# A change to a kernel

A Trainium2 kernel in Tile. Each change is traced through the code before it is run; then its result is given, and at the end why.

## The inputs

From the reference program:

~~~python
D_MODEL = 1024
BATCH = 1
SEQ = 1024
DEPTH = 2
CHUNK = 64
N_MEM = 256
NORM_EPS = 1e-6
NEG_BIG = -1e30
GATE_CLIP = 60.0
MIX_WIDTH = D_MODEL
POOL_WIDTH = MIX_WIDTH // 2
POOL_WINDOWS = (2, 4, 8, 16)
POOL_GROUPS = len(POOL_WINDOWS)
POOL_GROUP_DIM = POOL_WIDTH // POOL_GROUPS
REC_WIDTH = MIX_WIDTH - POOL_WIDTH
REC_EXPAND = 128
REC_HEADS = REC_WIDTH // REC_EXPAND
REC_HEAD_DIM = REC_WIDTH // REC_HEADS
ATT_HEADS = 16
ATT_HEAD_DIM = MIX_WIDTH // ATT_HEADS
BAND_CHUNKS = 8
BAND = (BAND_CHUNKS + 1) * CHUNK
REL_CLIP = 256
MEM_HEADS = 4
MEM_HEAD_DIM = D_MODEL // MEM_HEADS
FF_DIM = 4 * D_MODEL
N_EVEN = (DEPTH + 1) // 2
N_ODD = DEPTH // 2
kernel_name = 'hybrid_pool_hgrn2_chunkattn_trunk'
_drawn_inputs = setup_inputs
def setup_inputs(seed: int = 0) -> dict:
    key = jax.random.key(seed)
    ks = jax.random.split(key, 20)
    f32 = jnp.float32
    def dense(k, shape):
        return jax.random.normal(k, shape, f32) * shape[-2] ** -0.5
    return {
        'x': jax.random.normal(ks[0], (BATCH, SEQ, D_MODEL), f32),
        'mem': jax.random.normal(ks[1], (BATCH, N_MEM, D_MODEL), f32),
        'norm_gains': 1.0 + 0.05 * jax.random.normal(ks[2], (DEPTH, 6, D_MODEL), f32),
        'mem_norm_gain': 1.0 + 0.05 * jax.random.normal(ks[3], (D_MODEL,), f32),
        'w_in_ab': dense(ks[4], (N_EVEN, D_MODEL, POOL_WIDTH + 4 * REC_WIDTH)),
        'pool_w': dense(ks[5], (N_EVEN, POOL_GROUPS, POOL_GROUP_DIM, POOL_GROUP_DIM)),
        'pool_scale': 1.0 + 0.1 * jax.random.normal(ks[6], (N_EVEN, POOL_WIDTH), f32),
        'rec_lb_logits': 0.1 * jax.random.normal(ks[7], (N_EVEN, REC_WIDTH), f32),
        'rec_out_gain': 1.0 + 0.05 * jax.random.normal(ks[8], (N_EVEN, REC_HEAD_DIM), f32),
        'w_out_ab': dense(ks[9], (N_EVEN, MIX_WIDTH, D_MODEL)),
        'w_qkv': dense(ks[10], (N_ODD, D_MODEL, 3 * MIX_WIDTH)),
        'rel_bias': 0.1 * jax.random.normal(ks[11], (N_ODD, ATT_HEADS, 2 * REL_CLIP + 1), f32),
        'w_o_att': dense(ks[12], (N_ODD, MIX_WIDTH, D_MODEL)),
        'w_mem_q': dense(ks[13], (DEPTH, D_MODEL, D_MODEL)),
        'w_mem_kv': dense(ks[14], (DEPTH, D_MODEL, 2 * D_MODEL)),
        'w_mem_o': dense(ks[15], (DEPTH, D_MODEL, D_MODEL)),
        'w_ff1': dense(ks[16], (DEPTH, D_MODEL, FF_DIM)),
        'w_ff2': dense(ks[17], (DEPTH, FF_DIM, D_MODEL)),
    }
def setup_inputs(seed=0):
    import zlib
    import numpy as np
    out = dict(_drawn_inputs(seed))
    spreads = {}
    factors = {'rec_out_gain': 2.802, 'rel_bias': 6.292}
    for name, (base, spread) in spreads.items():
        noise = np.random.default_rng([zlib.crc32(name.encode()), seed]).standard_normal(out[name].shape)
        drawn = base * np.exp(spread * noise) if base else spread * noise
        out[name] = __import__('jax').numpy.asarray(drawn.astype(out[name].dtype))
    for name, factor in factors.items():
        out[name] = (out[name] * factor).astype(out[name].dtype)
    return out
~~~

## The kernel

This version passes the check below. Parts that the changes do not touch are left out, as marked.

~~~python
from contextlib import ExitStack, contextmanager
import numpy as np
import concourse.bass as bass
import concourse.tile as tile
from concourse import mybir
F32 = mybir.dt.float32
F32R = mybir.dt.float32r
BF16 = mybir.dt.bfloat16
U8 = mybir.dt.uint8
AF = mybir.ActivationFunctionType
ALU = mybir.AluOpType
AX = mybir.AxisListType
PSUM = bass.MemoryType.PSUM
DRAM = bass.MemoryType.DRAM
P = 128
S = 1024
D = 1024
KC = D // P
NT = S // P
NMEM = 256
EPS = 1e-6
NEG = -1e30
MEM_FILL = (1, 1, 0, 2)
MEM_W = ("w", "w", "a", "a")
QKV_FLUSH = {4: 1, 6: 1, 8: 9}
QKV_FIRST = 9
QKV_AHEAD = 2
FILL_FIRST = (3, 3, 4, 3, 3, 4, 3, 4)
FILL = (2, 2, 2, 3, 2, 2, 2, 3)
FILL_LAST = (2, 2, 2, 2, 2, 3, 3, 3)
FILL_AT = {0: (), 1: (0, 1), 2: (1, 1), 3: (1, 1, 1), 4: (1, 1, 2)}
MEM_STEP = 52
Z_STEPS = range(56, 63)
W_STEPS = {62: {0: "a"}, 63: {1: "a", 2: "w"}}
class Trunk:
    def __init__(self, tc, ctx, a, out):
        self.tc, self.nc, self.a, self.out = tc, tc.nc, a, out
        nc = self.nc
        pool = lambda name, **k: ctx.enter_context(tc.tile_pool(name=name, **k))
# ... lines 40 to 47 left out
        self.pending = []
# ... lines 49 to 53 left out
        self.s2 = pool("s2", bufs=2, space=PSUM)
# ... lines 55 to 57 left out
        self.ident = self.cp.tile([P, P], F32, name="ident")
        self.neghalf = self.cp.tile([P, 16], F32, name="neghalf")
        nc.gpsimd.memset(self.neghalf, -0.5)
    def nm(self, s):
        self.n += 1
        return f"{s}{self.n}"
    def phase(self, **tags):
        if self.actx is not None:
            self.actx.close()
        self.actx = ExitStack()
        self.n += 1
        self.actp = self.actx.enter_context(self.tc.tile_pool(name=f"ph{self.n}", bufs=1, reuse_waits="tile"))
        self.tags = tags
    def act(self, tag, shape=(P, D), dt=F32):
        if tag == "a":
            return self.ap.tile(list(shape), dt, tag="a", name=self.nm("a"))
        return self.actp.tile(list(shape), dt, tag=tag, bufs=self.tags[tag], name=self.nm(tag))
    def h8(self, shape, dt=F32, nm="h"):
        return self.h8p.tile(list(shape), dt, tag="h8", name=self.nm(nm))
    def ko(self):
        if "ko" in self.tags:
            self.kn = not self.kn
            if self.kn:
                return self.act("ko", (P, 512))
        return self.kop.tile([P, 512], F32, tag="ko", name=self.nm("ko"))
    def st(self, w=8):
        return self.stp.tile([P, 8], F32, tag="st", name=self.nm("st"))[:, :w]
    def p1(self, pool, tag):
        return pool.tile([P, 512], F32, tag=tag, name=self.nm(tag))
    def p2(self):
        return self.s2.tile([P, 1024], F32, tag="s2", name=self.nm("s2"))
    def wraw(self, src, shape, early=False):
        raw = self.act("x", shape) if early else self.rawp.tile(list(shape), F32, tag="raw", name=self.nm("raw"))
        self.nc.sync.dma_start(raw, src)
        return raw
    def wsplit(self, src, shape, pool="w", lo="pool", raw=None):
        nc = self.nc
        raw = raw if raw is not None else self.wraw(src, shape)
        mk = lambda t: self.wp.tile(list(shape), F32R, tag="w", name=self.nm("w")) if t == "w" else self.act(t, shape, F32R)
        h, l = [mk(t) for t in ((pool, pool) if isinstance(pool, str) else pool)]
        nc.scalar.copy(h, raw)
        if lo == "pool":
            nc.gpsimd.tensor_tensor(l, raw, h, op=ALU.subtract)
        else:
            nc.vector.tensor_tensor(l, raw, h, op=ALU.subtract)
        return h, l
    def wf(self, W, c0, lo="pool", pool="w"):
        return self.wsplit(W[:, c0:c0 + P].rearrange("(k p) f -> p k f", p=P), (P, KC, P), pool, lo)
    def mm(self, *a, **k):
        self.lastpe = self.nc.tensor.matmul(*a, **k).ins
    def tr(self, out, in_):
        self.lastpe = self.nc.tensor.transpose(out, in_, self.ident).ins
    @contextmanager
    def piece(self):
        if self.pe_prev is None:
            yield
        else:
            with self.tc.issue_after(self.pe_prev):
                yield
        self.pe_prev = self.lastpe
    def flush(self, n=9):
        for _ in range(min(n, len(self.pending))):
            f = self.pending.pop(0)
            with self.piece():
                f()
    def mm3(self, ps, terms):
        n = len(terms)
        for i, ((sh, sl), (mh, ml)) in enumerate(terms):
            self.mm(ps, sh, mh, start=(i == 0), stop=False)
            self.mm(ps, sh, ml, start=False, stop=False)
            self.mm(ps, sl, mh, start=False, stop=(i == n - 1))
    def natural(self, t):
        off = t.offset + 3 * P - 1
        return t[..., :2 * P], bass.AP(t.tensor, off, [list(d) for d in t.ap[:-1]] + [[P, 2], [-1, P]])
    def split(self, hi, lo, src, scale=1.0):
        nc = self.nc
        if isinstance(scale, float) and scale == 1.0:
            nc.scalar.copy(hi, src)
            nc.vector.tensor_tensor(lo, src, hi, op=ALU.subtract)
        else:
            nc.scalar.activation(hi, src, AF.Copy, scale=scale)
            nc.vector.scalar_tensor_tensor(lo, src, scale, hi, op0=ALU.mult, op1=ALU.subtract)
    def new_hT(self):
        return [[[None, None], [None, None]], [[None, None], [None, None]]]
    def hT_half(self, hT, half, kqs=(0, 1), nm="hT"):
        for kq in kqs:
            for i in range(2):
                hT[half][kq][i] = self.h8([P, 4, 512], F32R, nm)
    def col(self, hT, tb, k):
        t = hT[tb // 4][k // 4]
        sl = slice((tb % 4) * P, (tb % 4) * P + P)
        return t[0][:, k % 4, sl], t[1][:, k % 4, sl]
    def mov(self, hT, half, k):
        t = hT[half][k // 4]
        return t[0][:, k % 4, :], t[1][:, k % 4, :]
    def bcast_row(self, row, tag="x"):
        g = self.act(tag)
        self.nc.sync.dma_start(g, row.partition_broadcast(P))
        return g
    def rstd(self, ss, n, w=1):
        nc = self.nc
        r = self.st(w)
        nc.gpsimd.tensor_scalar(r, ss, 1.0 / n, EPS, op0=ALU.mult, op1=ALU.add)
        nc.gpsimd.tensor_tensor(r, r, self.neghalf[:, :w], op=ALU.pow)
        return r
    def norm_row(self, x, tmp, g):
        ss = self.st(1)
        self.nc.scalar.activation(tmp, x, AF.Square, accum_out=ss)
        r = self.rstd(ss, D)
        self.nc.vector.scalar_tensor_tensor(tmp, x, r, g, op0=ALU.mult, op1=ALU.mult)
    def to_hT(self, h, hT, tb, back=False):
        half = tb // 4
        if tb % 4 == 0:
            self.hT_half(hT, half)
        sl = slice((tb % 4) * P, (tb % 4) * P + P)
        for kq in range(2):
            ps = self.p1(self.tp, "tp")
            for j in range(4):
                self.tr(ps[:, j * P:(j + 1) * P], h[:, (kq * 4 + j) * P:(kq * 4 + j + 1) * P])
            pv = ps.rearrange("p (j t) -> p j t", j=4)
            if back:
                pv = bass.AP(pv.tensor, pv.offset + P - 1, [list(pv.ap[0]), [P, 4], [-1, P]])
            self.split(hT[half][kq][0][:, :, sl], hT[half][kq][1][:, :, sl], pv)
    def load_x(self, xsrc, tb):
        x = self.act("x")
        self.nc.sync.dma_start(x, xsrc[tb * P:(tb + 1) * P, :])
        return x
    def resid(self, y, yg, h, x, tb, xdst, gpost, gpre, junk, eng):
        nc = self.nc
        ss = self.st(1)
        nc.scalar.activation(junk, y, AF.Square, accum_out=ss)
        eng.tensor_tensor(yg, y, gpost, op=ALU.mult)
        r = self.rstd(ss, D)
        nc.vector.scalar_tensor_tensor(x, yg, r, x, op0=ALU.mult, op1=ALU.add)
        nc.sync.dma_start(xdst[tb * P:(tb + 1) * P, :], x)
        if gpre is not None:
            self.norm_row(x, h, gpre)
    def finish(self, ps, y, x, tb, xdst, gpost):
# ... lines 196 to 199 left out
        for n, sl in enumerate(hs):
            nc.vector.tensor_tensor(y[:, sl], y[:, sl], ps[n], op=ALU.add)
            nc.scalar.activation(junk[:, sl], y[:, sl], AF.Square, accum_out=ss[n])
            nc.vector.tensor_tensor(y[:, sl], y[:, sl], gpost[:, sl], op=ALU.mult)
            nc.gpsimd.tensor_scalar(t, ss[n], 1.0 / D, t if n else EPS, op0=ALU.mult, op1=ALU.add)
        nc.gpsimd.tensor_tensor(t, t, self.neghalf[:, :1], op=ALU.pow)
        for n, sl in enumerate(hs):
            nc.vector.scalar_tensor_tensor(x[:, sl], y[:, sl], t, x[:, sl], op0=ALU.mult, op1=ALU.add)
            (nc.scalar if n else nc.sync).dma_start(xdst[tb * P:(tb + 1) * P, sl], x[:, sl])
    def early_w(self, W, k, lo="dve", pool="a"):
        self.pre_w[k] = self.wsplit(W[k * P:(k + 1) * P, :], (P, D), pool, lo)
    def out_mm(self, y, n, zT, tb, ws, k0, k1):
        sl = slice(n * 512, n * 512 + 512)
        for k in range(k0, k1):
            (zh, zl), (wh, wl) = self.col(zT, tb, k), ws[k]
            self.mm(y[:, sl], zh, wh[:, sl], start=(k == 0), stop=False)
            self.mm(y[:, sl], zh, wl[:, sl], start=False, stop=False)
            self.mm(y[:, sl], zl, wh[:, sl], start=False, stop=(k == KC - 1))
    def out_parts(self, zT, nk):
        for tb in range(2):
            y = self.p2()
            self.pre_y[tb] = y, nk
            for n in range(2):
                with self.piece():
                    self.out_mm(y, n, zT, tb, self.pre_w, 0, nk)
                yield
    def out_proj(self, zT, W, xsrc, xdst, gi, mid=(), sums=False):
        nc = self.nc
        if "x" not in self.tags:
            self.phase(x=5)
        ismid = not isinstance(mid, tuple)
        mid = iter(mid)
        ws = []
        src = lambda k: W[k * P:(k + 1) * P, :]
        pre, self.pre_w = self.pre_w, {}
        raws = {k: self.wraw(src(k), (P, D), True) for k in range(len(pre), min(KC, len(pre) + 5))}
        for _ in range(3):
            next(mid, None)
        for k in range(KC):
            if k in pre:
                ws.append(pre[k])
                continue
            pools = "a", "w" if k == KC - 1 and not pre else "a"
            lo = "pool" if k in ((5, 7) if ismid else (3, 5, 7)) else "dve"
            ws.append(self.wsplit(src(k), (P, D), pools, lo, raws.get(k)))
            next(mid, None)
        for _ in mid:
# ... lines 247 to 254 left out
        for tb in range(NT):
# ... lines 256 to 258 left out
            with self.piece():
                y, k0 = pre_y[tb] if tb in pre_y else (self.p2(), 0)
                for k in range(k0, KC) if sums and tb == NT - 1 else (None,):
                    for n in range(2):
                        self.out_mm(y, n, zT, tb, ws, *((k0, KC) if k is None else (k, k + 1)))
            yg = self.act("x")
            junk = self.kop.tile([P, D], BF16, tag="ko", name=self.nm("ko"))
            self.resid(y, yg, yg, x, tb, xdst, gpost, gpre, junk, nc.vector)
            late.append(lambda tb=tb, yg=yg: to(yg, hT, tb))
            if tb > lag:
                with self.piece():
                    late.pop(0)()
        self.pending = late
        return hT
    def z_split(self, z, zT, k, half):
        src = z[k // 2][:, k % 2, half * 512:half * 512 + 512]
        t = zT[half][k // 4]
        self.split(t[0][:, k % 4, :], t[1][:, k % 4, :], src)
    def proj_f(self, w, hT, half):
        ps = self.p1(self.pj, "pj")
        wh, wl = w
        self.mm3(ps, [((wh[:, k, :], wl[:, k, :]), self.mov(hT, half, k)) for k in range(KC)])
        return ps
    def proj_pieces(self, ps, w, hT, half):
        wh, wl = w
        for g in range(0, KC * 3, KC):
            with self.piece():
                for j in range(g, g + KC):
                    k, t = j // 3, j % 3
                    mh, ml = self.mov(hT, half, k)
                    self.mm(ps, wl[:, k, :] if t == 2 else wh[:, k, :], ml if t == 1 else mh, start=(j == 0), stop=(j == 3 * KC - 1))
            if g < 2 * KC:
                yield
    def first(self):
        nc, W = self.nc, self.a["w_in_ab"][0]
        xs, raws = {}, {}
        def load_w(kk):
            raws[kk] = self.wraw(W[kk * 2 * P:(kk + 1) * 2 * P, 1536:2048].rearrange("(k p) f -> p k f", p=P), (P, 2, 512), kk == 3)
        def load_x(tb):
            xs[tb] = self.load_x(self.a["x"], tb)
        zero = self.act("a", (P, 512), BF16)
        nc.vector.memset(zero, 0.0)
        ps = self.p1(self.pj, "pj")
# ... lines 302 to 309 left out
        v = [self.h8([P, 4, 512], F32, "v") for _ in range(2)]
        ws = None
        for tb in range(NT):
            if tb not in xs:
                load_x(tb)
            t = self.act("a")
            self.norm_row(xs[tb], t, g)
            self.to_hT(t, hT, tb, tb % 4 > 1)
            if tb == 0:
                ws = [self.wsplit(None, (P, 2, 512), "a", "dve", raws[kk]) for kk in range(4)]
            ps = self.p1(self.pj, "pj")
            self.mm3(ps, [(self.col(hT, tb, k), (ws[k // 2][0][:, k % 2, :], ws[k // 2][1][:, k % 2, :])) for k in range(KC)])
            nc.scalar.copy(v[tb // 4][:, tb % 4, :], ps)
        return hT, v
    def mem_prep(self):
        nc = self.nc
        g = self.bcast_row(self.a["mem_norm_gain"][0])
        self.memT = self.dp.tile([P, KC, NMEM], F32, name="memT")
        o = [self.act("a", (P, 4, NMEM)) for _ in range(2)]
        for mb in range(2):
# ... lines 330 to 332 left out
            self.norm_row(x, t, g)
            for kq in range(2):
                ps = self.p1(self.tp, "tp")
                for j in range(4):
                    self.tr(ps[:, j * P:(j + 1) * P], t[:, (kq * 4 + j) * P:(kq * 4 + j + 1) * P])
                nc.scalar.copy(o[kq][:, :, mb * P:(mb + 1) * P], ps.rearrange("p (j t) -> p j t", j=4))
        for kq in range(2):
            nc.sync.dma_start(self.memT[:, kq * 4:kq * 4 + 4, :], o[kq])
    def mem_T(self, tag):
        nc = self.nc
        mT = []
        self.mT = lambda k, sl: (mT[k // 4][0][:, k % 4, sl], mT[k // 4][1][:, k % 4, sl])
        for kq in range(2):
            raw = self.wraw(self.memT[:, kq * 4:kq * 4 + 4, :], (P, 4, NMEM))
            mT.append([self.act(tag, (P, 4, NMEM), F32R) for _ in range(2)])
            for j in range(4):
                self.split(mT[kq][0][:, j, :], mT[kq][1][:, j, :], raw[:, j, :])
                yield
    def mem_T8(self):
        nc = self.nc
        h, l = [self.h8([P, KC, NMEM], F32R, "mT") for _ in range(2)]
        for kq in range(2):
            raw = self.rawp.tile([P, 4, NMEM], F32, tag="raw", name=self.nm("raw"))
            sl = slice(kq * 4, kq * 4 + 4)
            nc.sync.dma_start(raw, self.memT[:, sl, :])
            self.split(h[:, sl, :], l[:, sl, :], raw)
        return lambda k, sl: (h[:, k, sl], l[:, k, sl])
    def mem_kv(self, l, mk, tag, lo="pool"):
        nc = self.nc
        W = self.a["w_mem_kv"][l]
        kd = self.dp.tile([P, KC, NMEM], F32, name=f"memk{l}")
        vd = self.dp.tile([P, 2, D], F32, name=f"memv{l}")
# ... lines 365 to 378 left out
        for n in range(2):
            c0 = D + n * 512
            ps = [self.p1(self.pj, "pj") for _ in range(2)]
            for kk in range(4):
                wh, wl = self.wsplit(W[kk * 256:(kk + 1) * 256, c0:c0 + 512].rearrange("(k p) f -> p k f", p=P), (P, 2, 512), "w", "pool" if l else "dve")
                with self.piece():
                    for m in range(2):
# ... lines 386 to 393 left out
            for m in range(2):
                o = self.act(tag, (P, 512)) if tag else self.ko()
                nc.scalar.copy(o, ps[m])
                nc.scalar.dma_start(vd[:, m, n * 512:(n + 1) * 512], o)
            yield
    def mem_attn(self, l, hT, Wo):
# ... lines 400 to 405 left out
        def qproj(h):
            w = [self.wf(Wq, (2 * h + i) * P, "dve" if (h, i) == (1, 0) else "pool") for i in range(2)]
            qs[h] = [[self.act("a", (P, S), F32R) for _ in range(2)] for _ in range(2)]
            for half in range(2):
                for i in range(2):
                    ps = self.p1(self.pj, "pj")
                    yield from self.proj_pieces(ps, w[i], hT, half)
                    sl = slice(half * 512, half * 512 + 512)
                    self.split(qs[h][i][0][:, sl], qs[h][i][1][:, sl], ps)
                    yield
# ... lines 416 to 439 left out
        def probsT(p):
            pT = [self.act("x", (P, 2, 512), F32R) for _ in range(2)]
            for mc in range(2):
                ps = self.p1(self.tp, "tp")
                with self.piece():
                    for j in range(4):
                        self.tr(ps[:, j * P:(j + 1) * P], p[:, j, mc * P:(mc + 1) * P])
                self.split(pT[0][:, mc, :], pT[1][:, mc, :], ps)
            return pT
        def values(h, half, pT):
            if half == 0 and h < 3:
                z[h] = self.h8([P, 2, S], F32, "z")
            for c in range(2):
# ... lines 453 to 456 left out
                if h < 3:
                    nc.scalar.copy(z[h][:, c, half * 512:half * 512 + 512], ps)
                else:
                    t = zT[half][1]
# ... lines 461 to 463 left out
        K = [self.wsplit(kd[:, kq * 4:kq * 4 + 4, :], (P, 4, NMEM), "a", "pool") for kq in range(2)]
        for _ in range(5):
            next(fill)
        self.flush()
        V = [self.wsplit(vd[:, m, :], (P, D), "a", "pool") for m in range(2)]
        for _ in fill:
# ... lines 470 to 474 left out
        for i, (h, half) in enumerate(steps):
            if i < 7:
                p[i + 1] = scores(*steps[i + 1])
            if i == 6:
                for k in range(len(MEM_W)):
                    self.early_w(Wo, k, "dve", MEM_W[k])
                fill = self.out_parts(zT, len(MEM_W))
            for _ in range(min(i + 1, 2) if i < 6 else MEM_FILL[2 * i - 12]):
                next(fill, None)
            pT = probsT(p.pop(i))
            for _ in range(4 if i < 6 else MEM_FILL[2 * i - 11]):
                next(fill, None)
# ... lines 487 to 489 left out
            if i == 5:
                for hf in range(2):
                    self.hT_half(zT, hf, nm="zT")
                for k in range(6):
                    self.z_split(z, zT, k, 0)
                    self.zlate.append(lambda k=k: self.z_split(z, zT, k, 1))
        for _ in fill:
            pass
        return zT
    def to_set(self, h, A, tb):
# ... lines 500 to 506 left out
        sl = slice(j * P, j * P + P)
        pv = []
        for kq in range(2):
            ps = self.p1(self.tp, "tp")
            for i in range(4):
                self.tr(ps[:, i * P:(i + 1) * P], h[:, (kq * 4 + i) * P:(kq * 4 + i + 1) * P])
            pv.append(ps.rearrange("p (k t) -> p k t", k=4))
        c = lambda n: [t[:, :, sl] for t in A[n]]
        if half == 0:
            for kq, n in enumerate(("11", "12")):
                self.split(*c(n), pv[kq])
            return
        t = self.act("a", (P, 2, 4, P))
        nc.scalar.copy(t[:, 0], pv[0])
        self.split(*c("22"), pv[1])
        nc.vector.tensor_tensor(t[:, 1], pv[1], t[:, 0], op=ALU.add)
        self.split(*c("s1"), t[:, 1])
        f3 = A["f3"][j // 2][:, j % 2]
        nc.vector.tensor_tensor(f3, c("11")[0], pv[0], op=ALU.subtract)
        nc.vector.tensor_tensor(f3, f3, c("11")[1], op=ALU.add)
    def end_set(self, A):
        nc = self.nc
        for n in ("s2", "s3"):
            A[n] = [self.h8([P, 4, 512], F32R, "S") for _ in range(2)]
        A["s4"] = [[self.act("a", (P, 2, 512), F32R) for _ in range(2)] for _ in range(2)]
        f2 = [self.act("a", (P, 2, 4, P)) for _ in range(2)]
        tok = [slice(j * P, j * P + P) for j in range(4)]
        c = lambda n, j: [t[:, :, tok[j]] for t in A[n]]
        f = lambda t, j: t[j // 2][:, j % 2]
        def less(x, n, t, j):
            nc.vector.tensor_tensor(x, c(n, j)[0], t, op=ALU.subtract)
            nc.vector.tensor_tensor(x, x, c(n, j)[1], op=ALU.add)
        for j in range(4):
            less(f(f2, j), "22", f(A["f3"], j), j)
            self.split(*c("s2", j), f(f2, j))
        for j in range(4):
            self.split(*c("s3", j), f(A["f3"], j))
        for j in range(4):
            t = f(f2, j)
            less(t, "12", t, j)
            for i in range(2):
                self.split(*[A["s4"][m][i][:, :, tok[j]] for m in range(2)], t[:, 2 * i:2 * i + 2])
    SEVEN = "11", "12", "s1", "s2", "s4", "s3", "22"
    def sevens(self, W, A, evac, seq, ahead=3):
        nc = self.nc
        raws, ws, tmp, cs, banks, two = {}, {}, {}, {}, {}, []
        def load(n):
            if n not in raws and 256 * n < W.shape[1]:
                raws[n] = [self.wraw(W[kq * 512:kq * 512 + 512, 256 * n:256 * n + 256].rearrange("(k p) f -> p k f", p=P),
                                     (P, 4, 256), kq == 1) for kq in range(2)]
        def weights(n, i):
            load(n)
            load(n + 1)
            b = [[r[:, :, m * P:m * P + P] for m in range(2)] for r in raws[n]]
            if i in (2, 3) and n not in tmp:
                t = self.act("a", (P, 2, 4, P))
                tmp[n] = t[:, 0], t[:, 1]
                nc.vector.tensor_tensor(t[:, 0], b[0][1], b[0][0], op=ALU.subtract)
            t1, t2 = tmp.get(n, (None, None))
            src, x, y = ((b[0][0],), (b[1][0],), (t1,), (t2, b[1][1], t1), (b[1][1],), (t1, b[1][1], b[0][1]),
                         (t2, b[1][0], t2))[i] + (None, None) * (i in (0, 1, 2, 4))
            if x is not None:
                nc.vector.tensor_tensor(src, x, y, op=ALU.subtract)
            w = self.wp.tile([P, 2, 4, P], F32R, tag="w", name=self.nm("w"))
            nc.scalar.copy(w[:, 0], src)
            nc.vector.tensor_tensor(w[:, 1], src, w[:, 0], op=ALU.subtract)
            ws[n, i] = w
        def product(n, i, ps, first):
            w, a = ws.pop((n, i)), self.SEVEN[i]
            with self.piece():
                for k in range(4):
                    mh, ml = [x[:, k, :] for x in A[a]] if a != "s4" else [x[k // 2][:, k % 2, :] for x in A[a]]
                    for g, (v, m) in enumerate(((0, mh), (0, ml), (1, mh))):
                        self.mm(ps, w[:, v, k, :], m, start=(first and k + g == 0), stop=(k + g == 5), skip_group_check=not first)
        def run(n, i):
            if i == 0:
                if not two:
                    s2 = self.p2()
                    two.extend([s2[:, 512:], s2[:, :512]])
                banks[n] = [two.pop(), None]
                cs[n] = self.act("a", (P, 2, 512))
            p, r = banks[n]
            if i == 1:
                p = self.p1(self.pj, "pj")
            if i == 2:
                r = banks[n][1] = self.p1(self.tp, "tp")
            ps = r if i in (2, 4) else p
            product(n, i, ps, i < 3)
            c0, c1 = cs[n][:, 0, :], cs[n][:, 1, :]
            if i in (0, 2):
                nc.scalar.copy(c0, ps)
            elif i == 3:
                nc.scalar.copy(c1, ps)
            else:
                evac(n, *{1: (0, 0, ps, c0), 4: (1, 0, ps, c1), 5: (1, 1, ps, c0), 6: (0, 1, ps, None)}[i])
        todo = [x for x in seq if not callable(x)]
        for x in todo[:ahead]:
            weights(*x)
        todo = todo[ahead:]
        for x in seq:
            if callable(x):
                x()
                continue
            if todo:
                weights(*todo.pop(0))
            run(*x)
    def ff(self, l, A, xsrc, xdst, gi):
        nc = self.nc
        W1, W2 = self.a["w_ff1"][l], self.a["w_ff2"][l]
        act_d = [self.dp.tile([P, S], F32, name=f"ffa{l}_{f}") for f in range(32)]
        o = {}
        def evac(n, i, j, ps, add):
            f = 2 * n + i
            if f not in o:
                o[f] = self.act("a", (P, S))
            t = o[f][:, j * 512:j * 512 + 512]
            if add is None:
                nc.scalar.activation(t, ps, AF.Relu)
                nc.scalar.activation(t, t, AF.Square)
                for i in range(2):
                    nc.scalar.dma_start(act_d[2 * n + i], o.pop(2 * n + i))
            else:
                nc.vector.tensor_tensor(t, ps, add, op=ALU.add)
                nc.vector.scalar_tensor_tensor(t, t, 0.0, t, op0=ALU.max, op1=ALU.mult)
        def ends():
            self.flush()
            self.end_set(A)
        seq = [(0, 0), (0, 1), lambda: self.flush(len(self.pending) - 1), (1, 0), (1, 1), lambda: self.flush(), (2, 0), (2, 1)]
        seq += [(0, 2), (1, 2), lambda: self.end_set(A), (0, 3), (1, 3), (2, 3), (0, 5), (1, 5), (0, 4), (0, 6), (1, 4), (1, 6)]
        seq += [(2, i) for i in (2, 5, 4, 6)]
        seq += [(n, i) for n in range(3, 16) for i in (0, 1, 3, 2, 5, 4, 6)]
        self.sevens(W1, A, evac, seq)
        sizes = [2] * 14 + [4]
        starts = [sum(sizes[:i]) for i in range(len(sizes))]
        nb = len(sizes)
        a = {}
        def act(f):
            raw = self.wraw(act_d[f], (P, S), f % 2 == 1 and f < 28)
            t = self.h8([P, 2, S], F32R, "ff")
            nc.scalar.copy(t[:, 0], raw)
            (nc.vector if f % 4 == 0 else nc.gpsimd).tensor_tensor(t[:, 1], raw, t[:, 0], op=ALU.subtract)
            return t[:, 0], t[:, 1]
        y = []
        gpost = gpre = None
        hTn = None
        late = []
        for b in range(nb):
            fs = range(starts[b], starts[b] + sizes[b])
            a = {f: act(f) for f in fs}
            w2 = {f: self.wsplit(W2[f * P:(f + 1) * P, :], (P, D), "a", "pool" if f % 4 == 0 else "dve") for f in fs}
            last = b == nb - 1
            if last:
                gpost = self.bcast_row(self.a["norm_gains"][gi])
                if gi + 1 < 12:
                    gpre = self.bcast_row(self.a["norm_gains"][gi + 1])
                    hTn = self.new_hT()
            for tb in range(NT):
                if b == 0 and tb % 2 == 0:
                    y.append(self.h8([P, 2, D], F32, "y"))
                if last:
                    x = self.load_x(xsrc, tb)
                tsl = slice(tb * P, tb * P + P)
                fin = last and gpre is None and tb == NT - 1
                ps = self.p2() if not fin else None
                ph = [ps[:, n * 512:n * 512 + 512] if ps is not None else self.p1(self.pj, "pj") for n in range(2)]
                with self.piece():
                    for n in range(2):
                        sl = slice(n * 512, n * 512 + 512)
                        self.mm3(ph[n], [((a[f][0][:, tsl], a[f][1][:, tsl]), (w2[f][0][:, sl], w2[f][1][:, sl])) for f in fs])
                yt = y[tb // 2][:, tb % 2, :]
                if fin:
                    self.finish(ph, yt, x, tb, xdst, gpost)
                    break
                if b == 0:
                    nc.scalar.copy(yt, ps)
                else:
                    nc.vector.tensor_tensor(yt, yt, ps, op=ALU.add)
                if last:
                    self.resid(yt, self.act("a"), yt, x, tb, xdst, gpost, gpre, ps, nc.gpsimd)
                    if hTn is not None:
                        late.append(lambda tb=tb, yt=yt: self.to_hT(yt, hTn, tb))
                        if tb >= 3:
                            with self.piece():
                                late.pop(0)()
        self.pending = late
        return hTn
    def even_consts(self):
        nc, a = self.nc, self.a
        c = lambda shape, nm, dt=F32: self.cp.tile(shape, dt, name=nm)
# ... lines 696 to 717 left out
        nc.scalar.activation(e, lg, AF.Exp)
        nc.vector.tensor_reduce(mx, e.unsqueeze(2), axis=AX.X, op=ALU.add)
        nc.vector.reciprocal(rs, mx)
        nc.vector.tensor_tensor(e, e, rs, op=ALU.mult)
        nc.vector.tensor_reduce(mx, e.unsqueeze(2), axis=AX.X, op=ALU.add)
        nc.vector.tensor_tensor(self.lb, mx, e, op=ALU.subtract)
        nc.vector.tensor_scalar(self.lb, self.lb, 0.0, 1.0, op0=ALU.max, op1=ALU.min)
        nc.vector.tensor_scalar(self.lb1, self.lb, -1.0, 1.0, op0=ALU.mult, op1=ALU.add)
    def even_mixer(self, hT, v):
        nc, a = self.nc, self.a
        W = a["w_in_ab"][0]
# ... lines 729 to 732 left out
        def pool_branch(g):
            w = self.wf(W, g * P)
            u = self.act("a", (P, S))
            for half in range(2):
                ps = self.proj_f(w, hT, half)
                s0, s1 = self.natural(ps[:, :])
                m = half * 512 + 256
                nc.scalar.copy(u[:, half * 512:m], s0)
                nc.scalar.copy(u[:, m:m + 256].rearrange("p (c t) -> p c t", c=2), s1)
            cur = u
            for i in range(g + 1):
                sh = 1 << i
                nx = self.act("x", (P, S))
                nc.vector.tensor_tensor(nx[:, sh:], cur[:, sh:], cur[:, :S - sh], op=ALU.add)
                nc.vector.tensor_copy(nx[:, :sh], cur[:, :sh])
                cur = nx
# ... lines 749 to 752 left out
            nc.vector.scalar_tensor_tensor(u[:, e:], cur[:, e:], 1.0 / win, u[:, e:], op0=ALU.mult, op1=ALU.subtract)
            pooled.append(u)
        o = [self.h8([P, 4, 512], F32, "o") for _ in range(2)]
        ssr = [self.st(8) for _ in range(4)]
        def fq(h):
# ... lines 758 to 764 left out
            nc.scalar.activation(fz, fz, AF.Sigmoid)
            nc.vector.scalar_tensor_tensor(fz, kk, self.lb[:, h:h + 1], fz, op0=ALU.mult, op1=ALU.add)
            nc.vector.tensor_scalar(kk, kk, self.lb1[:, h:h + 1], None, op0=ALU.mult)
            wq = self.wf(W, 512 + h * P)
            q = self.act("a", (P, S))
            for half in range(2):
                ps = self.proj_f(wq, hT, half)
                nc.scalar.copy(q[:, half * 512:half * 512 + 512], ps)
            return fz, kk, q
        def rec(h, fz, kk, q):
            A = self.act("a", (P, NT, P))
            T = self.act("a", (P, S))
            tot8 = self.st(8)
            H = NT // 2
            C = self.act("a", (P, S))
            def ap(t, off, *dims):
                v = t[:, :]
                return bass.AP(v.tensor, v.offset + off, [list(v.ap[0])] + [list(d) for d in dims])
            for hf in range(2):
                ps = self.p2()
                sl = slice(hf * 512, hf * 512 + 512)
                qk = self.act("x", (P, 2, 512), F32R)
                raw = self.act("x", (P, 512))
                nc.vector.tensor_tensor(raw, q[:, sl], kk[:, sl], op=ALU.mult)
                nc.scalar.copy(qk[:, 0], raw)
                nc.gpsimd.tensor_tensor(qk[:, 1], raw, qk[:, 0], op=ALU.subtract)
                for i in range(2):
# ... lines 792 to 796 left out
            for lev in range(7):
# ... lines 798 to 800 left out
                for hf in range(2):
                    o0, t0 = hf * 512, tin + hf * 2 * n
                    blk = [[2 * hh, n // 2], [1, hh]]
                    ps = self.p2()
                    both = (lev % 2) * 512 + hf * 256
                    nc.scalar.copy(C[:, both:both + 256].rearrange("p (n two h) -> p n two h", two=2, h=hh),
                                   ap(kk, o0, [2 * hh, 128 // hh], [256 + hh, 2], [1, hh]))
                    for c in range(2):
# ... lines 809 to 821 left out
            for b in range(2):
                ps = self.p1(self.tp, "tp")
                for j in range(4):
                    c = b * 4 + j
                    self.tr(ps[:, j * P:(j + 1) * P], kk[:, c * P:(c + 1) * P])
                nc.scalar.copy(kt[:, b * 4:b * 4 + 4, :], ps.rearrange("p (j d) -> p j d", j=4))
            st = fz.rearrange("p (c e) -> p c e", c=NT)
            vs = lambda c: v[c // 4][:, c % 4, h * P:(h + 1) * P]
            pu = self.p2()
            for c in range(NT - 1):
                self.mm(pu[:, c * P:c * P + P], kt[:, c, :], vs(c), start=True, stop=True)
            for c in range(NT - 1):
# ... lines 834 to 836 left out
                else:
                    nc.vector.scalar_tensor_tensor(st[:, c, :], st[:, c - 1, :], tot8[:, c:c + 1], pc, op0=ALU.mult, op1=ALU.add)
            for b in range(2):
                ps = self.p1(self.tp, "tp")
# ... lines 841 to 854 left out
        def gate(h):
            w = self.wf(W, 2048 + h * P)
            for half in range(2):
                if h % 2 == 0:
                    sg[half][h // 2] = self.act("a", (P, 2, 512))
                ps = self.proj_f(w, hT, half)
                nc.scalar.activation(sg[half][h // 2][:, h % 2, :], ps, AF.Silu)
        def rec_T(h):
            for half in range(2):
                ps = self.p1(self.tp, "tp")
                for j in range(4):
                    self.tr(ps[:, j * P:(j + 1) * P], o[half][:, j, h * P:(h + 1) * P])
                g = sg[half][h // 2][:, h % 2, :]
                nc.vector.scalar_tensor_tensor(g, ps, self.ogain[:, 0:1], g, op0=ALU.mult, op1=ALU.mult)
        def pool_out(g):
            for half in range(2):
                ps = self.p1(self.tp, "tp")
                u = pooled[g][:, half * 512:half * 512 + 512]
                self.mm(ps, self.pw[:, g, :], u, start=True, stop=True)
                nc.scalar.activation(u, ps, AF.Copy, scale=self.pscale[:, g:g + 1])
# ... lines 875 to 886 left out
        def zsplits(half):
            for g in range(4):
                t = zT[half][0]
                self.split(t[0][:, g, :], t[1][:, g, :], pooled[g][:, half * 512:half * 512 + 512])
            for hp in range(2):
                t = zT[half][1]
                s0, s1 = self.natural(sg[half][hp][:, :, :])
                self.split(*[t[i][:, 2 * hp:2 * hp + 2, :256] for i in range(2)], s0)
                self.split(*[t[i][:, 2 * hp:2 * hp + 2, 256:].rearrange("p k (c t) -> p k c t", c=2) for i in range(2)], s1)
# ... lines 896 to 899 left out
        def mid():
            for n in range(20):
                if n == 4:
                    zsplits(1)
                next(kv, None)
                yield
        return zT, mid()
    def bias_prep(self):
        nc = self.nc
        rb = self.act("x", (16, 513))
        nc.sync.dma_start(rb, self.a["rel_bias"][0])
        ext = self.act("x", (16, 640))
        nc.vector.tensor_copy(ext[:, :319], rb[:, 512:513].to_broadcast([16, 319]))
        v = rb[:, 512:513]
        rev = bass.AP(v.tensor, v.offset, [list(v.ap[0]), [-1, 321]])
        nc.vector.tensor_copy(ext[:, 319:640], rev)
        self.ext = self.dp.tile([16, 64, 640], F32, name="ext_d")
        nc.sync.dma_start(self.ext, ext.unsqueeze(1).to_broadcast([16, 64, 640]))
    def load_bias(self, h):
        nc = self.nc
        b = self.act("bias", (P, 640))
        e = self.ext[h]
        src = bass.AP(e.tensor, e.offset + 63, [[639, 64], [1, 576]])
        nc.gpsimd.memset(b[0:64, 576:640], NEG)
        nc.gpsimd.memset(b[64:128, 0:64], NEG)
        nc.sync.dma_start(b[0:64, 0:576], src)
        nc.sync.dma_start(b[64:128, 64:640], src)
        return b
    def odd_mixer(self, hT):
        nc, a = self.nc, self.a
        W = a["w_qkv"][0]
        self.phase(bias=2, p=4, qd=3, ko=1)
        z = [None] * 4
        def qkv_units():
            tiles = [(pr, i) for pr in range(8) for i in range(3)]
            ws = {}
            def need(n):
                if n < len(tiles) and tiles[n] not in ws:
                    pr, i = tiles[n]
                    ws[pr, i] = self.wf(W, i * D + pr * P, "dve" if n < 3 else "pool", "a" if n == 2 else "w")
                    shape = (P, S) if i < 2 else (P, 4, 2, P)
                    qkv.setdefault(pr, []).append([self.act("a", shape, F32R) for _ in range(2)])
            order = [(0, i, half) for half in range(2) for i in range(3)]
            order += [(pr, i, half) for pr in range(1, 8) for i in range(3) for half in range(2)]
            late = None
            for o, (pr, i, half) in enumerate(order):
                for q, j, _ in order[o:o + 2]:
                    need(q * 3 + j)
                w, t = ws[pr, i], qkv[pr][i]
                ps = self.p1(self.pj, "pj")
                it = self.proj_pieces(ps, w, hT, half)
# ... lines 951 to 956 left out
                if i == 0:
                    self.split(t[0][:, sl], t[1][:, sl], ps, scale=0.125)
                elif i == 1:
                    for hd in range(2):
                        own, oth = slice(hd * 64, hd * 64 + 64), slice(64 - hd * 64, 128 - hd * 64)
                        nc.scalar.copy(t[hd][own, sl], ps[own])
                        nc.vector.tensor_tensor(t[hd][oth, sl], ps[own], t[hd][own, sl], op=ALU.subtract)
                else:
                    vt = self.ko()
                    nc.scalar.copy(vt, ps)
                    def late(vt=vt, t=t[half]):
                        ps = self.p1(self.tp, "tp")
                        with self.piece():
                            for j in range(4):
                                self.tr(ps[:, j * P:(j + 1) * P], vt[:, j * P:(j + 1) * P])
                        pv = ps.rearrange("p (j f) -> p j f", j=4)
                        for par in range(2):
                            hi = t[:, :, par, par * 64:par * 64 + 64]
                            lo = t[:, :, par, 64 - par * 64:128 - par * 64]
                            self.split(hi, lo, pv[:, :, par * 64:par * 64 + 64])
                yield pr
            late()
        def twice(pr, mp, hd):
            ts = []
            for q in qkv[pr][0]:
                ts.append(self.act("qd", (P, 256), F32R))
                for r in range(2):
                    nc.gpsimd.tensor_scalar(ts[-1][r * 64:r * 64 + 64, :], q[hd * 64:hd * 64 + 64, mp * 256:mp * 256 + 256], 1.0, 1.0,
                                            op0=ALU.mult, op1=ALU.mult)
            return ts
        def scores(qd, pr, mp, hd):
            k = qkv[pr][1]
            out = []
            for m in (2 * mp, 2 * mp + 1):
                wd = min(640, 128 * m + 128)
                j0 = 640 - wd
                k0 = 128 * m - 512 + j0
                ps = self.p2()
                parts = [(0, 320), (320, 320)] if wd == 640 else [(0, wd)]
                ms = slice((m % 2) * P, (m % 2) * P + P)
# ... lines 997 to 1003 left out
                if wd == 640:
                    r3 = lambda t: t.rearrange("p (i j) -> p i j", i=2)
                    sv, pv, bv = r3(ps)[:, :, :320], r3(p), r3(bias[hd])
                else:
                    sv, pv, bv = ps[:, :wd], p[:, :wd], bias[hd][:, j0:]
                mn, sm, rc = self.st(1), self.st(1), self.st(1)
                nc.vector.tensor_tensor_reduce(out=pv, in0=sv, in1=bv, op0=ALU.add, op1=ALU.min, scale=-1.0, scalar=-NEG, accum_out=mn)
                nc.scalar.activation(p[:, :wd], p[:, :wd], AF.Exp, bias=mn, scale=-1.0, accum_out=sm)
                nc.vector.reciprocal(rc, sm)
                nc.gpsimd.tensor_scalar(p[:, :wd], p[:, :wd], rc, 1.0, op0=ALU.mult, op1=ALU.mult)
                out.append((p, k0 // P, m))
            return out
        def probsT(mp, pt, fill):
            cs = list(range(pt[0][1], 2 * mp + 2))
            pT = {}
            for g in range(0, len(cs), 2):
                tps = self.p1(self.tp, "tp")
                T = self.act("a", (P, 2, 2, 256), F32R)
                rng = []
                with self.piece():
                    for i, c in enumerate(cs[g:g + 2]):
                        has = [j for j in range(2) if pt[j][1] <= c <= pt[j][2]]
                        for j in has:
                            pc = (c - pt[j][1]) * P
                            self.tr(tps[:, i * 256 + j * P:i * 256 + (j + 1) * P], pt[j][0][:, pc:pc + P])
                        rng.append((i * 256 + has[0] * P, i * 256 + (has[-1] + 1) * P))
                        pT[c] = (T, i, has)
                if len(rng) == 2 and rng[0][1] == rng[1][0]:
                    rng = [(rng[0][0], rng[1][1])]
                fl = T.rearrange("p x i t -> p x (i t)")
# ... lines 1034 to 1037 left out
        def values(pr, mp, hd, pT):
            vt = qkv[pr][2]
            pp = slice(hd * 64, hd * 64 + 64)
            seq = sorted(pT, key=lambda c: -len(pT[c][2]))
            pv = self.p1(self.tp, "tp")
            with self.piece():
                for n, c in enumerate(seq):
                    T, i, has = pT[c]
                    sl = slice(has[0] * P, (has[-1] + 1) * P)
                    lh = vt[c // 4][:, c % 4, hd, :]
                    self.mm(pv[:, sl], lh, T[:, 0, i, sl], start=(n == 0), stop=False)
                    self.mm(pv[:, sl], lh, T[:, 1, i, sl], start=False, stop=(n == len(seq) - 1))
            other = slice(64 - hd * 64, 128 - hd * 64)
            ts = slice(mp * 256, (mp + 1) * 256)
            zz = z[pr // 2][pp, pr % 2, ts]
            nc.scalar.copy(zz, pv[other, :256])
            nc.vector.tensor_tensor(zz, zz, pv[pp, :256], op=ALU.add)
            if pr == 7 and hd == 1:
                t = zT[mp // 2][1]
# ... lines 1057 to 1061 left out
        for n in range(QKV_FIRST):
            next(unit)
            if n in QKV_FLUSH:
                self.flush(QKV_FLUSH[n])
        mem = mT = None
        def run_fill(n):
            nonlocal mem
            for _ in range(n):
                if next(unit, None) is None:
                    if mem is None:
                        for _ in mT:
                            pass
                        mem = self.mem_kv(1, self.mT, None)
                    next(mem, None)
        steps = [(pr, mp, hd) for pr in range(8) for mp in range(4) for hd in range(2)]
        bias = [self.load_bias(h) for h in range(2)]
        qd = {n: twice(*steps[n]) for n in range(2)}
        s = {0: scores(qd.pop(0), *steps[0])}
        pend = None
        run_fill(QKV_AHEAD)
        for i, (pr, mp, hd) in enumerate(steps):
            if mp == 0 and hd == 0 and pr % 2 == 0:
                z[pr // 2] = self.h8([P, 2, S], F32, "z")
            if i == min(Z_STEPS):
                for hf in range(2):
                    self.hT_half(zT, hf, nm="zT")
            if i + 1 < len(steps):
                if steps[i + 1][1:] == (0, 0):
                    bias = [self.load_bias(2 * pr + 2 + h) for h in range(2)]
                s[i + 1] = scores(qd.pop(i + 1), *steps[i + 1])
            if i == MEM_STEP:
                mT = self.mem_T("a")
            if mT:
                next(mT, None)
            if i + 2 < len(steps):
                qd[i + 2] = twice(*steps[i + 2])
            if pend:
# ... lines 1099 to 1101 left out
            def fill():
                if parts:
                    run_fill(parts.pop(0))
            if i in Z_STEPS:
                k = i - min(Z_STEPS)
                self.z_split(z, zT, k, 0)
                self.zlate.append(lambda k=k: self.z_split(z, zT, k, 1))
            for k, pool in W_STEPS.get(i, {}).items():
                self.early_w(a["w_o_att"][0], k, "dve", pool)
# ... lines 1111 to 1123 left out
    def run(self):
        a = self.a
        xs = [a["x"]] + [self.dp.tile([S, D], F32, name=f"xs{i}") for i in range(5)] + [self.out]
        self.kv_d = {}
        self.phase(x=5)
        hT, v = self.first()
        for l in range(2):
            i, mid = 3 * l, ()
            if l == 0:
                zT, mid = self.even_mixer(hT, v)
                Wo = a["w_out_ab"][0]
            else:
                zT = self.odd_mixer(hT)
                Wo = a["w_o_att"][0]
            hT = self.out_proj(zT, Wo, xs[i], xs[i + 1], l * 6 + 1, mid)
            zT = self.mem_attn(l, hT, a["w_mem_o"][l])
            hT = self.out_proj(zT, a["w_mem_o"][l], xs[i + 1], xs[i + 2], l * 6 + 3, sums=True)
            hT = self.ff(l, hT, xs[i + 2], xs[i + 3], l * 6 + 5)
def build(tc, args, out):
    with ExitStack() as ctx:
        t = Trunk(tc, ctx, args, out)
        t.run()
        t.actx.close()
def constants():
    ident = np.eye(P, dtype=np.float32)
    s = np.arange(P)[:, None]
    masks = np.zeros((P, 7, 2, 64), np.float32)
    for lev in range(7):
        h = 1 << lev
        for ab in range(2):
            cols = np.array([t for t in range(P) if (t // h) % 2 == 1 - ab])
            masks[:, lev, ab] = (s // (2 * h) == cols // (2 * h)) & ((s // h) % 2 == ab)
    masks = masks.reshape(P, 7, P)
    inv = np.broadcast_to((1.0 / np.arange(1, 17, dtype=np.float32)).astype(np.float32), (P, 16)).copy()
    return {"c_ident": ident, "c_masks": masks, "c_inv": inv}
_INS = ['x', 'mem', 'norm_gains', 'mem_norm_gain', 'w_in_ab', 'pool_w', 'pool_scale', 'rec_lb_logits',
        'rec_out_gain', 'w_out_ab', 'w_qkv', 'rel_bias', 'w_o_att', 'w_mem_q', 'w_mem_kv', 'w_mem_o',
        'w_ff1', 'w_ff2']
def kernel(**inputs):
# ... lines 1163 to 1172 left out
    for name, arr in host.items():
        arrays[f"in_{name}_dram"] = arr
        args[name] = nc.dram_tensor(f"in_{name}_dram", arr.shape, mybir.dt.from_np(arr.dtype), kind="ExternalInput").ap()
    out = nc.dram_tensor("out_0_dram", (S, D), F32, kind="ExternalOutput").ap()
# ... lines 1177 to 1181 left out
~~~

## The check

Each version is built for the chip and then run in the instruction-level simulator with its race detector on. The run must end, and the outputs must be finite and agree with the reference within bounds. A version can fail by a data race, a semaphore race, a deadlock, NaN or inf, wrong values, a read of memory that it has not written, or a refusal by the build. The simulator fills memory that was never written with NaN and refuses most reads of bytes that still belong to an earlier tile. Tile gives a tile its slot at its first write; tiles of one tag take their slots in the order in which the code first writes them, while other ready work may be reordered; a deadlock over slots is found when the kernel is built.

## Change 1, to the kernel above

~~~diff
--- before.py
+++ after.py
@@ -549,11 +549,11 @@
     SEVEN = "11", "12", "s1", "s2", "s4", "s3", "22"
     def sevens(self, W, A, evac, seq, ahead=3):
         nc = self.nc
-        raws, ws, tmp, cs, banks, two = {}, {}, {}, {}, {}, []
+        raws, ws, tmp, banks, two = {}, {}, {}, {}, []
         def load(n):
             if n not in raws and 256 * n < W.shape[1]:
                 raws[n] = [self.wraw(W[kq * 512:kq * 512 + 512, 256 * n:256 * n + 256].rearrange("(k p) f -> p k f", p=P),
-                                     (P, 4, 256), kq == 1) for kq in range(2)]
+                                     (P, 4, 256), kq == 1 or n == 3) for kq in range(2)]
         def weights(n, i):
             load(n)
             load(n + 1)
@@ -580,11 +580,9 @@
                         self.mm(ps, w[:, v, k, :], m, start=(first and k + g == 0), stop=(k + g == 5), skip_group_check=not first)
         def run(n, i):
             if i == 0:
-                if not two:
-                    s2 = self.p2()
-                    two.extend([s2[:, 512:], s2[:, :512]])
-                banks[n] = [two.pop(), None]
-                cs[n] = self.act("a", (P, 2, 512))
+                if n < 2:
+                    two.append(self.p2())
+                banks[n] = [two[n % 2][:, n // 2 % 2 * 512:n // 2 % 2 * 512 + 512], None]
             p, r = banks[n]
             if i == 1:
                 p = self.p1(self.pj, "pj")
@@ -592,13 +590,7 @@
                 r = banks[n][1] = self.p1(self.tp, "tp")
             ps = r if i in (2, 4) else p
             product(n, i, ps, i < 3)
-            c0, c1 = cs[n][:, 0, :], cs[n][:, 1, :]
-            if i in (0, 2):
-                nc.scalar.copy(c0, ps)
-            elif i == 3:
-                nc.scalar.copy(c1, ps)
-            else:
-                evac(n, *{1: (0, 0, ps, c0), 4: (1, 0, ps, c1), 5: (1, 1, ps, c0), 6: (0, 1, ps, None)}[i])
+            evac(n, i, ps)
         todo = [x for x in seq if not callable(x)]
         for x in todo[:ahead]:
             weights(*x)
@@ -615,26 +607,26 @@
         W1, W2 = self.a["w_ff1"][l], self.a["w_ff2"][l]
         act_d = [self.dp.tile([P, S], F32, name=f"ffa{l}_{f}") for f in range(32)]
         o = {}
-        def evac(n, i, j, ps, add):
-            f = 2 * n + i
-            if f not in o:
-                o[f] = self.act("a", (P, S))
-            t = o[f][:, j * 512:j * 512 + 512]
-            if add is None:
+        def evac(n, i, ps):
+            c, j = {0: (0, 1), 1: (0, 0), 2: (0, 1), 3: (1, 0), 4: (1, 0), 5: (1, 1), 6: (0, 1)}[i]
+            if (n, c) not in o:
+                o[n, c] = self.act("a", (P, 2, 512))
+            t = o[n, c][:, j, :]
+            if i in (0, 2, 3):
+                nc.scalar.copy(t, ps)
+            elif i == 6:
                 nc.scalar.activation(t, ps, AF.Relu)
                 nc.scalar.activation(t, t, AF.Square)
-                for i in range(2):
-                    nc.scalar.dma_start(act_d[2 * n + i], o.pop(2 * n + i))
+                for c in range(2):
+                    nc.scalar.dma_start(act_d[2 * n + c], o.pop((n, c)).rearrange("p j t -> p (j t)"))
             else:
-                nc.vector.tensor_tensor(t, ps, add, op=ALU.add)
+                nc.vector.tensor_tensor(t, ps, t if i == 4 else o[n, 0][:, 1, :], op=ALU.add)
                 nc.vector.scalar_tensor_tensor(t, t, 0.0, t, op0=ALU.max, op1=ALU.mult)
-        def ends():
-            self.flush()
-            self.end_set(A)
-        seq = [(0, 0), (0, 1), lambda: self.flush(len(self.pending) - 1), (1, 0), (1, 1), lambda: self.flush(), (2, 0), (2, 1)]
-        seq += [(0, 2), (1, 2), lambda: self.end_set(A), (0, 3), (1, 3), (2, 3), (0, 5), (1, 5), (0, 4), (0, 6), (1, 4), (1, 6)]
-        seq += [(2, i) for i in (2, 5, 4, 6)]
-        seq += [(n, i) for n in range(3, 16) for i in (0, 1, 3, 2, 5, 4, 6)]
+        seq = [(0, 0), (0, 1), lambda: self.flush(len(self.pending) - 1), (1, 0), (1, 1), lambda: self.flush()]
+        seq += [(2, 0), (2, 1), (3, 0), (3, 1), (0, 2), (1, 2), lambda: self.end_set(A)]
+        seq += [(0, 3), (1, 3), (0, 5), (1, 5), (2, 3), (3, 3), (0, 4), (2, 2), (0, 6), (1, 4), (3, 2), (1, 6)]
+        seq += [(2, 5), (3, 5), (2, 4), (2, 6), (3, 4), (3, 6)]
+        seq += [(n, i) for n in range(4, 16) for i in (0, 1, 3, 2, 5, 4, 6)]
         self.sevens(W1, A, evac, seq)
         sizes = [2] * 14 + [4]
         starts = [sum(sizes[:i]) for i in range(len(sizes))]
~~~

### Trace

1. The diff, hunk by hunk.
   - `sevens` drops `cs`. For `n == 3`, both halves of `raws[n]` now come from tag "x" (`kq == 1 or n == 3`).
   - `run`, `i == 0`: `p2()` is called only for n=0 and n=1. Later n reuse 512-column halves of those two PSUM tiles. The "a" tile `cs[n]` goes.
   - `run`, end: every product calls `evac(n, i, ps)`.
   - `ff`: `evac` keeps two "a" tiles `(P, 2, 512)` per n, `o[n, 0]` and `o[n, 1]`, which also hold the saved partials. The unused `ends` goes. `seq` interleaves n=0..3 instead of n=0..2.

2. Values. Old mapping: product 1 gives rows 2n, half 0, adding the copy of product 0. Product 4 gives rows 2n+1, half 0, adding the copy of p after 3. Product 5 gives rows 2n+1, half 1, adding the copy of r after 2. Product 6 gives rows 2n, half 1, adding nothing. New: 0 copies into `o[n,0][:,1]`, and 1 writes `o[n,0][:,0] = ps + o[n,0][:,1]`. 2 overwrites `o[n,0][:,1]`, and 3 copies into `o[n,1][:,0]`. 4 computes `ps + t` in place there. 5 writes `o[n,1][:,1] = ps + o[n,0][:,1]`. 6 writes `o[n,0][:,1]`. The four quadrants match the old ones, and the DMA of `o[n,c]` viewed as `p (j t)` is [128,1024], the shape of `act_d[2n+c]`.

3. Does any order overwrite a saved half too soon? Needed per n: 0 first, 1 before 2, 2 before 5, 3 before 4, 3 before 5 on p, 2 before 4 on r, and 5 and 4 before 6. Numbering the new items: 0 (0,0), 1 (0,1), 2 (1,0), 3 (1,1), 4 (2,0), 5 (2,1), 6 (3,0), 7 (3,1), 8 (0,2), 9 (1,2), `end_set`, 10 (0,3), 11 (1,3), 12 (0,5), 13 (1,5), 14 (2,3), 15 (3,3), 16 (0,4), 17 (2,2), 18 (0,6), 19 (1,4), 20 (3,2), 21 (1,6), 22 (2,5), 23 (3,5), 24 (2,4), 25 (2,6), 26 (3,4), 27 (3,6). n=0: 0,1,2,3,5,4,6. n=2: 0,1,3,2,5,4,6. n=1 follows n=0 and n=3 follows n=2. n=4..15: 0,1,3,2,5,4,6. Every condition holds, and the reuse of a half is an ordinary tracked WAR or RAW inside one tile.

4. Weight temporaries. `t1` is written at the first of 2 or 3, read by 2 and 3, and overwritten by 5; `t2` is written by 3 and changed by 6. So 2 and 3 must precede 5, and 3 must precede 6. Every sequence in step 3 does so, and weights are built in that same order (`todo.pop(0)`). The set operands fit as well: products 0, 1 and 2 use "11", "12" and "s1", which `to_set` fills; "s2", "s3" and "s4" appear only from item 10, after `end_set`.

5. PSUM halves. n=0: tile 0, columns 0–511. n=1: tile 1, 0–511. n=2: tile 0, 512–1023. n=3: tile 1, 512–1023. n=4 returns to tile 0, 0–511; n=15 is tile 1, 512–1023. Each half is 512·4 = 2048 B, one bank. Could a `start` of one n clear another's partial sum? The Trainium skill's PSUM page limits the clear to the bank that holds the output; n=2's start is in the other bank from n=0's. n=4's start comes at item 28, after (0,6) at item 18, and the tile dependence orders it behind the last Scalar read. Accumulations 3, 5 and 6 keep `start` False, so the bits set by product 0 stay.

6. Do the two `p2` tiles meet earlier or later users? They follow out_proj's `y` tiles, whose reads are all emitted before. The later `self.p2()` in the W2 loop waits for (14,6) and (15,6), which need nothing from it. No cycle.

7. Tag "tp": `r` lives from product 2 to product 4. r0 and r1 are made at items 8 and 9. r2 comes at 17, after (0,4) at 16; r3 comes at 20, after (1,4) at 19. (4,2) follows (2,4). At most two are live, as in the passing code, and the flushes lie before item 8. Tag "pj" is used only within a product 1.

8. Tag "a": does the interleave need more slots than before? The pool's count is left out, so the old demand sets a floor. Old, at the first writes of `s4` in `end_set`: cs0–2 (3), o0, o2, o4 (3), tmp0–2 (3; tmp2 from the weights three ahead), f2 (2), s4 (4) = 15, with f3 already released. New, at the same point: o(0..3,0) 4, tmp0–1 2, f2 2, s4 4 = 12.
   New, at item 14: s4 4, o(0..3,0) 4, o(0,1), o(1,1), o(2,1) 3, tmp0–3 4 = 15. At item 15 the weights of item 18, (0,6), come first and end tmp0; then o(3,1) keeps the count at 15. That release needs w slots freed by earlier products, none of which needs o(3,1). After (0,6) the count falls. Peak 15 against 15; other persistent members of A weigh on both equally.

9. Tag "raw": n=0, 1, 2 take one each and are live together, as in the old order. n=3 takes none, so the next is n=4's, which waits for raw 0, last read by weights (0,5). Without the diversion n=3 would have been a fourth live tile, needed before (0,2); the `n == 3` term closes that.

10. Tag "x": n=0, 1, 2 take one each and n=3 takes two, five live at once; weights (3,1) need the fifth before weights (0,2) can proceed. Are there five? The printed phases with this tag have `x=5`, and out_proj opens `self.phase(x=5)` when none exists. mem_attn's opening lines are left out, so its phase is not decided here. Pending `yg` tiles also sit in "x", but the flush after item 3 precedes (2,0) on PE and needs no new weight, so those slots come free before (3,0). The sixth, n=4's, waits for weights (0,6), which need nothing of n=4.

11. Sync queue: raws[4] is issued at item 3 and may block. Later sync loads are raws[5] and on, which come from weights (4,0); the `act_d` stores go on the Scalar queue. Nothing needed for n=0..3 stands behind the blocked load.

12. Operand legality: `tensor_tensor(t, ps, t)` has one PSUM input and an SBUF fp32 output on Vector. The copies and activations on Scalar are the old kind. GpSimd gets no PSUM operand.

13. Weighing: values, order, banks and the "a" count all close. The riskiest new access is the fifth simultaneous "x" tile for n=3, matched by `x=5` where printed; mem_attn's hidden phase is the residue, and a smaller count there would mean a slot deadlock. The forecast is that the version passes.

Verdict before the run: it passes the check (chance of passing: 84 in 100).

### Result

The version passed the check.

## Why change 1 passed

A near version deadlocked:

~~~text
DeadlockException: Deadlock detected!
Tile raw874_5663 (needed by I-5664, InstDMACopy from kernel.py::91) is waiting for a slot of tag 'raw' of pool 'raw' (bufs=3); all of that tag's slots are held by raw862_5624, raw864_5628, raw868_5638.
Tile x939_6206 (needed by I-6207, InstDMACopy from kernel.py::91) is waiting for a slot of tag 'x' of pool 'ph1' (bufs=5); all of that tag's slots are held by x863_5626, x865_5630, x869_5640, x875_5665, x885_5724.
If the tiles on a line above must be live at the same time, raise bufs= for their tag or give some of them another tag.
  line 1169, in kernel: with tile.TileContext(nc, schedule_with_timeline_sim=True) as tc:
~~~

From that version to this one:

~~~diff
--- before.py
+++ after.py
@@ -554,5 +554,5 @@
             if n not in raws and 256 * n < W.shape[1]:
                 raws[n] = [self.wraw(W[kq * 512:kq * 512 + 512, 256 * n:256 * n + 256].rearrange("(k p) f -> p k f", p=P),
-                                     (P, 4, 256), kq == 1) for kq in range(2)]
+                                     (P, 4, 256), kq == 1 or n == 3) for kq in range(2)]
         def weights(n, i):
             load(n)
~~~

The place most open to breaking is the load for `n == 3`. `seq` now puts (3, 0) and (3, 1) before (0, 2), so `weights(3, 0)` needs `raws[3][0]` while the first halves for n=0, 1 and 2 are still live. Their last reader is `(t1, b[1][1], b[0][1])`, product 5, and weights (0, 5) come after (3, 0) in the order of tag "w".

The near version shows what happens without the term. `raw874_5663` waits while `raw862_5624`, `raw864_5628` and `raw868_5638` hold all three slots of `'raw'` (bufs=3). Likely these are n=3 and n=0, 1, 2, as the paired names `x863`, `x865`, `x869` and `x875` suggest. The second line, `x939_6206`, is likely a later n queued behind the same stop.

`kq == 1 or n == 3` sends both halves of n=3 to "x". That makes 1+1+1+2 = 5 tiles, exactly bufs=5 of `ph1`. The next "x" tile, n=4's, waits only for weights (0, 6), which use nothing of n=4. The next `'raw'` tile, also n=4's, waits for weights (0, 5). The deciding rule is first-write order within a tag, with the slot counts from the message.

On a chip. No chip run of this version is shown, and a pass in the simulator leaves that open.

The trace in hindsight. The forecast was right. Steps 9 and 10 decided it: three live `'raw'` tiles, n=3 diverted, five "x" tiles, and both next tiles released by weights that come before (4, 0). The near run confirms the fourth-live-tile account in step 9. The recounts hold: 15 "a" tiles before and after, and at most two live in "tp". Step 10 left mem_attn's phase open and step 9 never had the `'raw'` count, both resting on left-out lines; the message prints bufs=5 and bufs=3, and the pass closes the rest for this build.

To carry over. When a product order starts one more block before the first block's last weight read, count the raw tiles live at that point per tag. Then check that the next tile of each tag waits only for a step that uses nothing of that tile or of what stands behind it.
